# A change to a kernel

A Trainium2 kernel in Tile. Each change is traced through the code before it is run; then its result is given, and at the end why.

## The inputs

From the reference program:

~~~python
D_MODEL = 2048
BATCH = 1
SEQ = 512
DEPTH = 1
HEAD_DIM = 64
RWKV_WIDTH = 3 * D_MODEL // 8
POOL_WIDTH = D_MODEL // 4
SB_WIDTH = D_MODEL - RWKV_WIDTH - POOL_WIDTH
D_MIX = RWKV_WIDTH + POOL_WIDTH + SB_WIDTH
RWKV_HEADS = RWKV_WIDTH // HEAD_DIM
SB_HEADS = SB_WIDTH // HEAD_DIM
DECAY_RANK = 64
ICLR_RANK = 64
POOL_WINDOWS = (2, 4, 8, 16)
POOL_GROUPS = len(POOL_WINDOWS)
POOL_GROUP_WIDTH = POOL_WIDTH // POOL_GROUPS
SB_BLOCK = 128
RMS_EPS = 1e-6
GN_EPS = 64e-5
A_COLS = 4 * RWKV_WIDTH + DECAY_RANK + ICLR_RANK
B_COLS = 2 * POOL_WIDTH
C_COLS = 4 * SB_WIDTH
IN_COLS = A_COLS + B_COLS + C_COLS
kernel_name = "hymba_rwkv7_pool_stickbreak"
_first_inputs = setup_inputs
_narrow_inputs = setup_inputs
~~~

The reference program's inputs, by name, type and shape:

~~~text
x: float32 [1, 512, 2048]
norm_g: float32 [1, 2048]
w_in: float32 [1, 2048, 7296]
mu_a: float32 [1, 3200]
w_up: float32 [1, 64, 768]
w0: float32 [1, 768]
a_up: float32 [1, 64, 768]
a0: float32 [1, 768]
k_k: float32 [1, 768]
k_a: float32 [1, 768]
r_k: float32 [1, 12, 64]
gn_g: float32 [1, 768]
gn_b: float32 [1, 768]
pool_w: float32 [1, 4, 128, 128]
pool_scale: float32 [1, 512]
qn_g: float32 [1, 64]
kn_g: float32 [1, 64]
w_out: float32 [1, 2048, 2048]
~~~

## The kernel

This version passes the check below.

~~~python
import math
from contextlib import ExitStack, contextmanager
import concourse.bass as bass
import concourse.tile as tile
from concourse import mybir
from concourse._compat import with_exitstack
F32 = mybir.dt.float32
F32R = mybir.dt.float32r
AF = mybir.ActivationFunctionType
ALU = mybir.AluOpType
P = 128
D = 2048
T = 512
HD = 64
C = 64
NC_ = T // C
KT = D // P
NPAIR = 6
NPOOL = 4
WINDOWS = (2, 4, 8, 16)
RMS_EPS = 1e-6
GN_EPS = 64e-5
V_G = 0
V_MU = 16
V_W0 = 41
V_A0 = 47
V_KK = 53
V_KA = 59
V_RK = 65
V_GNG = 71
V_GNB = 77
V_PS = 83
V_QN = 87
V_KN = 88
NV = 89
K_ID = 0
K_ONE = 128
K_STRICT = 256
K_INCL = 320
K_ICNT = 384
K_UNIT = 448
NK = 449
NFIRST = 3
BANKS = {"pj": 2, "g": 3, "c": 2, "y": 1}
MARGIN = 2.5
TIGHT = 0.8
AHEAD = 300
EVACUATE = 25
DL = 4.0
SCAN = 150
TP = 16
def tile_order():
    tiles = [("wdad", 0)]
    for p in range(NPAIR):
        tiles += [("k", p), ("r", p)] if p == 0 else []
        tiles += [("cq", p), ("ck", p), ("cv", p), ("cg", p)]
        tiles += [("k", p + 1), ("r", p + 1)] if p + 1 < NPAIR else []
        tiles += [("v", p), ("ga", p)]
    for g in range(NPOOL):
        tiles += [("pu", g), ("pg", g)]
    return tiles
def tile_column(kind, i):
    rw, dec, pool = 768, 64, 512
    a_cols = 4 * rw + 2 * dec
    base = {
        "r": 0, "k": rw, "v": 2 * rw, "ga": 3 * rw, "wdad": 4 * rw,
        "pu": a_cols, "pg": a_cols + pool,
        "cq": a_cols + 2 * pool, "ck": a_cols + 2 * pool + rw,
        "cv": a_cols + 2 * pool + 2 * rw, "cg": a_cols + 2 * pool + 3 * rw,
    }[kind]
    return base + i * P
TILES = tile_order()
TILE_INDEX = {t: n for n, t in enumerate(TILES)}
MU_TILES = [t for t in TILES if t[0] in ("wdad", "k", "r", "v", "ga")]
MU_INDEX = {t: n for n, t in enumerate(MU_TILES)}
Y_TILE = {("a", i): i for i in range(6)} | {("b", i): 6 + i for i in range(4)} | {("c", i): 10 + i for i in range(6)}
Y_ORDER = [0, 1, 2, 3, 4, 10, 11, 12, 13, 14, 6, 7, 8, 9, 5, 15]
class Pace:
    def __init__(self):
        self.now = 0.0
        self.ready = {}
        self.read = {}
        self.busy = {"dve": [], "act": [], "pool": []}
        self.slots = {}
        self.queue = 0.0
        self.urgent = False
    @staticmethod
    def key(a):
        return a.tensor.name if hasattr(a, "tensor") else a.name
    @staticmethod
    def free(a):
        n = 1
        for e in a.shape[1:]:
            n *= e
        return n
    def place(self, eng, at, cost):
        q = self.busy[eng]
        i, t = 0, at
        for i, (b, e) in enumerate(q):
            if e <= t:
                continue
            if t + cost <= b:
                q.insert(i, (t, t + cost))
                break
            t = e
        else:
            q.append((t, t + cost))
        del q[:-80]
        return t + cost
    def cost(self, eng, f, out, ins):
        n = self.free(out)
        if eng == "act":
            return 0.2 + n * 0.00083
        if eng == "pool":
            if f in ("memset", "affine_select"):
                return 0.2 + n * 0.0015
            return 0.1 + n * 0.0031
        if f == "tensor_tensor_scan":
            n *= 2
        if f in ("tensor_scalar", "memset"):
            n *= 0.5
        return 0.165 + n * 0.00104
    read_psum = frozenset()
    def record(self, eng, f, out, ins):
        at = self.now
        for a in ins:
            at = max(at, self.ready.get(self.key(a), 0.0))
        if self.urgent:
            end = at + 0.9 + self.cost(eng, f, out, ins)
        else:
            end = self.place(eng, at, self.cost(eng, f, out, ins))
        self.ready[self.key(out)] = end + 0.12
        for a in ins:
            k = self.key(a)
            self.read[k] = max(self.read.get(k, 0.0), end)
    def matmul(self, out, lhsT, rhs):
        n = self.free(rhs)
        m = self.free(lhsT)
        if rhs.dtype == F32R:
            c = max(n / 2400.0 + 0.010, 0.19 * m / 128)
        else:
            c = max(4 * max(n, 64) / 2400.0, 0.214 if m > 64 else 0.1) * (0.6 if m <= 64 or rhs.shape[0] <= 64 else 1.0)
        self.now += c + 0.004
        self.ready[self.key(out)] = self.now + 0.28
    def transfer(self, out, src):
        at = max(self.now, self.ready.get(self.key(src), 0.0))
        if at < self.now + 1.0:
            at = self.queue = max(at, self.queue) + 0.45
        self.ready[self.key(out)] = at + DL
    def bank(self, tag, bufs, nm):
        q = self.slots.setdefault(tag, [])
        if len(q) >= bufs:
            q.remove(min(q, key=lambda k: self.read.get(k, 1e9)))
        q.append(nm)
    def bank_at(self, tag, bufs):
        q = self.slots.get(tag, [])
        if len(q) < bufs:
            return 0.0
        return min(self.read.get(k, 1e9) for k in q)
class Timed:
    def __init__(self, engine, eng, pace):
        self.engine, self.eng, self.pace = engine, eng, pace
    def __getattr__(self, f):
        call = getattr(self.engine, f)
        if f == "preload_act_table_set":
            return call
        def issue(*args, **kw):
            aps = [a for a in list(args) + list(kw.values()) if hasattr(a, "shape")]
            out = kw["out"] if "out" in kw else args[0]
            ins = [a for a in aps if a is not out]
            if f != "memset":
                self.pace.record(self.eng, f, out, ins)
            return call(*args, **kw)
        return issue
@with_exitstack
def hybrid_trunk_kernel(ctx: ExitStack, tc: tile.TileContext, x, xT, w_in, w_out, vecs, consts, up_w, pool_w, out):
    nc = tc.nc
    pace = Pace()
    pe = nc.tensor
    dve, act, pool = Timed(nc.vector, "dve", pace), Timed(nc.scalar, "act", pace), Timed(nc.gpsimd, "pool", pace)
    def dma(out, in_, queue=nc.sync):
        pace.transfer(out, in_)
        queue.dma_start(out=out, in_=in_)
    cp = ctx.enter_context(tc.tile_pool(name="cp", bufs=1))
    hp = ctx.enter_context(tc.tile_pool(name="hp", bufs=1))
    wp = ctx.enter_context(tc.tile_pool(name="wp", bufs=2))
    yp = ctx.enter_context(tc.tile_pool(name="yp", bufs=1))
    rp = ctx.enter_context(tc.tile_pool(name="rp", bufs=1))
    ap = ctx.enter_context(tc.tile_pool(name="ap", bufs=1))
    tp = ctx.enter_context(tc.tile_pool(name="tp", bufs=TP))
    dr = ctx.enter_context(tc.tile_pool(name="dr", bufs=2, space=bass.MemoryType.DRAM))
    ps = ctx.enter_context(tc.tile_pool(name="ps", bufs=1, space=bass.MemoryType.PSUM))
    uid = [0]
    def name(s):
        uid[0] += 1
        return f"{s}_{uid[0]}"
    TW = T + 16
    def tmpr(s="tr"):
        return tp.tile([P, TW], F32R, tag="t", name=name(s))[:, 0:T]
    def tmp(s="t", cols=T):
        return tp.tile([P, TW], F32, tag="t", name=name(s))[:, 0:cols]
    def bank(tag, s):
        t = ps.tile([P, 512], F32, tag=tag, bufs=BANKS[tag], name=name(s))
        pace.bank(tag, BANKS[tag], Pace.key(t))
        return t
    def pj():
        return bank("pj", "pj")
    def gb(s="g"):
        return bank("g", s)
    def cb(s="c"):
        return bank("c", s)
    vec = cp.tile([P, NV], F32, name="vec")
    dma(out=vec, in_=vecs)
    kon = cp.tile([P, NK], F32, name="kon")
    ident = kon[:, K_ID:K_ID + P]
    bone = kon[:, K_ONE:K_ONE + P]
    strict = kon[:, K_STRICT:K_STRICT + C]
    incl = kon[:, K_INCL:K_INCL + C]
    unit = kon[:, K_UNIT:K_UNIT + 1]
    ones_c = cp.tile([P, P], F32, name="ones_c")
    dve.memset(ones_c, 1.0)
    bone_r = cp.tile([P, P], F32R, name="bone_r")
    bmean_r = cp.tile([P, P], F32R, name="bmean_r")
    fresh = cp.tile([P, T], F32, name="fresh")
    pool.memset(fresh, 1.0)
    pool.memset(fresh[:, 0:T:C], 0.0)
    biases = cp.tile([P, 4], F32, name="biases")
    for i, b in enumerate((RMS_EPS, GN_EPS, -0.5, 0.0)):
        dve.memset(biases[:, i:i + 1], b)
    eps_rms, eps_gn, neg_half = biases[:, 0:1], biases[:, 1:2], biases[:, 2:3]
    nvec = cp.tile([P, 20], F32, name="nvec")
    def load_constants():
        dma(out=kon, in_=consts)
        dve.tensor_copy(out=bone_r, in_=bone)
        dve.tensor_scalar(bmean_r, bone, 1.0 / HD, None, ALU.mult)
        dve.tensor_scalar(nvec[:, 0:12], vec[:, V_W0:V_W0 + 12], -1.0, None, ALU.mult)
        dve.tensor_scalar(nvec[:, 13:19], vec[:, V_KA:V_KA + 6], -1.0, 1.0, ALU.mult, ALU.add)
        dve.tensor_scalar(nvec[:, 12:13], vec[:, V_QN:V_QN + 1], HD ** -0.5, None, ALU.mult)
    amr_flat = rp.tile([P, NC_ * 4 * C], F32, tag="amr", name="amr")
    amr = amr_flat.rearrange("p (c a t) -> p c a t", c=NC_, a=4)
    lt_flats = [rp.tile([P, NC_ * 2 * C], F32, tag=f"lt{i}", name=f"lt{i}") for i in range(2)]
    lts = [a.rearrange("p (c h t) -> p c h t", c=NC_, h=2) for a in lt_flats]
    hh = [hp.tile([P, T], F32R, tag=f"hh{k}", name=f"hh{k}") for k in range(KT)]
    hl = [hp.tile([P, T], F32R, tag=f"hl{k}", name=f"hl{k}") for k in range(KT)]
    rstd = cp.tile([P, T], F32, name="rstd")
    xsum = cp.tile([P, 2, 4], F32, name="xsum")
    warm = ps.tile([P, 512], F32, tag="pj", bufs=BANKS["pj"], name="warm")
    for _ in range(11):
        pe.matmul(warm[:, 0:P], ones_c, ones_c, start=True, stop=True)
    xk = []
    raw0 = {}
    KQ = 4
    for pl, tag, parts in ((ap, "q2", 1), (ap, "k2", 1), (ap, "w30", 1), (rp, "bk", 2), (rp, "bx", 4),
                           (rp, "uv", 2), (None, "amr", 3), (ap, "w20", 1), (ap, "w21", 1)):
        if pl is None:
            xt = amr_flat[:, 0:parts * T].rearrange("p (k t) -> p k t", k=parts)
        else:
            xt = pl.tile([P, parts, T], F32, tag=tag, bufs=2 if tag in ("bk", "bx") else 1, name=name("x"))
        k = len(xk)
        dma(out=xt, in_=xT[k:k + parts].rearrange("k p t -> p k t"))
        xk += [xt[:, i, :] for i in range(parts)]
        for n in range(NFIRST if len(xk) > 2 else 1):
            j = n if len(xk) > 2 else len(xk) - 1
            kq = 0 if len(xk) < 4 else (len(xk) - 1) // KQ
            if (kq, j) not in raw0:
                raw0[kq, j] = tmp("fr")
                dma(out=raw0[kq, j], in_=w_in[j, :, kq * KQ * P:(kq + 1) * KQ * P])
    def load_h(k):
        g = vec[:, V_G + k:V_G + k + 1]
        act.activation(hh[k], xk[k], AF.Copy, scale=g)
        dve.scalar_tensor_tensor(hl[k], xk[k], g, hh[k].bitcast(F32), ALU.mult, ALU.subtract)
    def row_sums():
        for i in range(8):
            xs = lt_flats[i % 2]
            dma(out=xs, in_=x[(i // 2) * P:(i // 2 + 1) * P, (i % 2) * (D // 2):(i % 2 + 1) * (D // 2)])
            act.activation(xs, xs, AF.Square, accum_out=xsum[:, i % 2, i // 2:i // 2 + 1])
    def newton_rsqrt(ms, eps, bias, t=None):
        y0 = tmp("y0")
        act.activation(y0, ms, AF.Ln, bias=bias)
        act.activation(y0, y0, AF.Exp, scale=-0.5)
        t = tmp("nt") if t is None else t
        act.activation(t, y0, AF.Square)
        dve.scalar_tensor_tensor(t, ms, eps, t, ALU.add, ALU.mult)
        act.activation(t, t, AF.Copy, scale=-0.5, bias=1.5)
        return y0, t
    def emit_rstd():
        rt = cp.tile([P, 3, 4], F32, name="rt")
        ms, y0, t = rt[:, 0, :], rt[:, 1, :], rt[:, 2, :]
        dve.tensor_tensor(ms, xsum[:, 0, :], xsum[:, 1, :], ALU.add)
        dve.tensor_scalar(ms, ms, 1.0 / D, RMS_EPS, ALU.mult, ALU.add)
        act.activation(y0, ms, AF.Ln)
        act.activation(y0, y0, AF.Exp, scale=-0.5)
        dve.tensor_tensor(t, y0, y0, ALU.mult)
        dve.tensor_tensor(t, ms, t, ALU.mult)
        dve.tensor_scalar(t, t, -0.5, 1.5, ALU.mult, ALU.add)
        dve.tensor_tensor(y0, y0, t, ALU.mult)
        dg = tmp("dg")
        for i in range(4):
            dve.tensor_scalar(dg[:, i * P:(i + 1) * P], ident, y0[:, i:i + 1], None, ALU.mult)
        rb = gb("rb")
        pe.matmul(rb, ones_c, dg, start=True, stop=True)
        dve.tensor_copy(out=rstd, in_=rb)
    tasks = []
    def mm(o, lhsT, rhs, start=True, stop=True):
        pe.matmul(o, lhsT, rhs, start=start, stop=stop)
        pace.matmul(o, lhsT, rhs)
    def transpose(o, src):
        pe.transpose(o, src, ident)
        pace.now += 0.11
        pace.ready[Pace.key(o)] = pace.now + 0.28
    def need(*tiles, tag=None, margin=MARGIN):
        def at():
            t = max([pace.ready.get(Pace.key(a), 0.0) for a in tiles] + [0.0])
            return margin + (max(t, pace.bank_at(tag, BANKS[tag])) if tag else t)
        return at
    def need2(*tiles):
        def at():
            q = pace.slots.get("g", [])
            t = max([pace.ready.get(Pace.key(a), 0.0) for a in tiles] + [0.0])
            free = sorted([pace.read.get(k, 1e9) for k in q] + [0.0] * (BANKS["g"] - len(q)))
            return MARGIN + max(t, free[1])
        return at
    @contextmanager
    def urgent():
        with tc.high_priority(offset=SCAN):
            pace.urgent = True
            yield
            pace.urgent = False
    def soon(*tiles):
        return need(*tiles, margin=-1.5)
    def spawn(gen):
        tasks.append([gen, lambda: 0.0])
    def pump(force=False):
        for t in list(tasks):
            while t in tasks and (force or t[1]() <= pace.now):
                try:
                    t[1] = next(t[0])
                except StopIteration:
                    tasks.remove(t)
                    break
                if t[1] is None:
                    t[1] = lambda: 0.0
                    break
    got = {}
    def split(src):
        h = tmpr("sh")[:, 0:src.shape[-1]]
        l = tmpr("sl")[:, 0:src.shape[-1]]
        act.copy(out=h, in_=src)
        dve.tensor_tensor(l, src, h.bitcast(F32), ALU.subtract)
        return h, l
    def block_sum(o, blocks, parts):
        mm(o, blocks, parts[0], True, False)
        mm(o, blocks, parts[1], False, True)
    HK = KT // 2
    def split_weights(src):
        raw = wp.tile([P, HK * P], F32, tag="raw", bufs=2, name=name("raw"))
        dma(out=raw, in_=src)
        wh = wp.tile([P, HK * P], F32R, tag="wh", name=name("wh"))
        wl = wp.tile([P, HK * P], F32R, tag="wl", name=name("wl"))
        act.copy(out=wh, in_=raw)
        dve.tensor_tensor(wl, raw, wh.bitcast(F32), ALU.subtract)
        return wh, wl
    def three(out_ps, ah, al, bh, bl, first, last):
        mm(out_ps, ah, bh, first, False)
        pump()
        mm(out_ps, ah, bl, False, False)
        pump()
        mm(out_ps, al, bh, False, last)
        pump()
    stream = []
    for n in range(NFIRST, len(TILES)):
        for half in range(2):
            stream.append(w_in[n, :, half * HK * P:(half + 1) * HK * P])
    first_out = len(stream)
    for n in range(4):
        for kk in range(KT // 2):
            stream.append(w_out[n, kk])
    fetched = {}
    def fetch(i):
        if i < len(stream) and i not in fetched:
            with tc.high_priority(offset=AHEAD if i > 1 else 60):
                fetched[i] = split_weights(stream[i])
    def weights(i):
        fetch(i)
        fetch(i + 1)
        return fetched.pop(i)
    def project(n):
        o = pj()
        for half in range(2):
            wh, wl = weights(2 * (n - NFIRST) + half)
            for j in range(HK):
                k = half * HK + j
                sl = slice(j * P, (j + 1) * P)
                three(o, wh[:, sl], wl[:, sl], hh[k], hl[k], k == 0, k == KT - 1)
        return o
    def scaled(o):
        u = tmp("u")
        with tc.high_priority(offset=EVACUATE):
            dve.tensor_tensor(u, o, rstd, ALU.mult)
        return u
    def shifted(o, n, dst=None):
        mu = vec[:, V_MU + MU_INDEX[TILES[n]]:V_MU + MU_INDEX[TILES[n]] + 1]
        u = tmp("u", T + 1)
        pool.memset(u[:, 0:1], 0.0)
        with tc.high_priority(offset=EVACUATE):
            dve.tensor_tensor(u[:, 1:], o, rstd, ALU.mult)
        d = tmp("d")
        pool.tensor_tensor(d, u[:, :T], u[:, 1:], ALU.subtract)
        s = dst if dst is not None else d
        dve.scalar_tensor_tensor(s, d, mu, u[:, 1:], ALU.mult, ALU.add)
        return s
    def sigmoid(src, bias=None, post=None):
        e = tmp("e")
        if bias is None:
            act.activation(e, src, AF.Exp, scale=-1.0)
        else:
            act.activation(e, src, AF.Exp, scale=-1.0, bias=bias)
        pool.tensor_scalar(e, e, 1e18, None, ALU.min)
        act.activation(e, e, AF.Ln, bias=1.0)
        if post is None:
            act.activation(e, e, AF.Exp, scale=-1.0)
        else:
            act.activation(e, e, AF.Exp, scale=-1.0, bias=post)
        return e
    yt = {}
    yd = {}
    def ytile(branch, i):
        n = Y_TILE[(branch, i)]
        yt[n] = yp.tile([P, T], F32, tag=f"y{branch}{i % 2}", name=f"y{n}")
        return yt[n]
    def put_away(branch, i):
        n = Y_TILE[(branch, i)]
        if n not in Y_ORDER[-2:]:
            yd[n] = dr.tile([P, T], F32, tag=f"y{n}", bufs=1, name=f"yd{n}")
            dma(out=yd[n], in_=yt.pop(n))
    def scratch(tag, s):
        return yp.tile([P, T], F32, tag=tag, name=name(s))
    def silu_into(dst, src):
        s = sigmoid(src)
        pool.tensor_tensor(dst, src, s, ALU.mult)
    wd2 = cp.tile([P, T], F32R, name="wd2")
    ad2 = cp.tile([P, T], F32R, name="ad2")
    lo, hi = slice(0, HD), slice(HD, P)
    quad = ((0, lo, hi), (1, hi, lo))
    B = 32
    def rwkv(p):
        col = lambda v: vec[:, v + p:v + p + 1]
        lt = lts[p % 2]
        while ("k", p) not in got or (p > 0 and not done.get(("inv", p - 1))):
            yield None
        ks = got.pop(("k", p))
        up = tmp("up", 2 * P)
        dma(out=up, in_=up_w[p])
        uph, upl = split(up)
        sq = tmp("sq")
        act.activation(sq, ks, AF.Square, scale=col(V_KK))
        sqp = split(sq)
        yield need(uph, upl, wd2, tag="g")
        dec = gb("dec")
        mm(dec, uph[:, 0:P], wd2, True, False)
        mm(dec, upl[:, 0:P], wd2, False, True)
        lam = sigmoid(dec, bias=nvec[:, p:p + 1], post=neg_half)
        yield need(ad2, tag="g")
        av = gb("av")
        mm(av, uph[:, P:2 * P], ad2, True, False)
        mm(av, upl[:, P:2 * P], ad2, False, True)
        a = sigmoid(av, bias=nvec[:, 6 + p:7 + p])
        yield need(*sqp, tag="g")
        ss = gb("ss")
        block_sum(ss, bone_r, sqp)
        rn = sq
        dve.tensor_scalar(rn, ss, 1e-24, None, ALU.max)
        act.activation(rn, rn, AF.Ln)
        act.activation(rn, rn, AF.Exp, scale=-0.5)
        yield soon(lam)
        c = tmp("c")
        dve.tensor_tensor_scan(c, fresh, lam, 0.0, ALU.mult, ALU.add)
        e = tmp("E", NC_ * (C + 1)).rearrange("p (c t) -> p c t", c=NC_)
        pool.memset(e[:, :, 0:1], 1.0)
        c3 = c.rearrange("p (c t) -> p c t", t=C)
        act.activation(e[:, :, 1:], c3, AF.Exp, scale=-1.0)
        ei = lam
        act.activation(ei, c, AF.Exp)
        ei3 = ei.rearrange("p (c t) -> p c t", t=C)
        ec = rp.tile([P, NC_], F32, tag="ec", bufs=2, name=name("ec"))
        pool.tensor_copy(out=ec, in_=e[:, :, C])
        yield soon(rn)
        kkn = rn
        dve.scalar_tensor_tensor(kkn, ks, col(V_KK), rn, ALU.mult, ALU.mult)
        kk3 = kkn.rearrange("p (c t) -> p c t", t=C)
        ba = c
        dve.tensor_tensor(ba, kkn, a, ALU.mult)
        ba3 = ba.rearrange("p (c t) -> p c t", t=C)
        kp = a
        act.activation(a, a, AF.Identity, scale=col(V_KA), bias=nvec[:, 13 + p:14 + p])
        dve.tensor_tensor(kp, a, ks, ALU.mult)
        kp3 = kp.rearrange("p (c t) -> p c t", t=C)
        while (p > 0 and not done.get(("mid", p - 1))) or (p > 1 and not done.get(("rwkv", p - 2))):
            yield None
        bk = rp.tile([P, NC_, 2, C], F32, tag="bk", bufs=2, name=name("bk"))
        for h, s, other in quad:
            dve.scalar_tensor_tensor(bk[s, :, h, :], ba3[s], -1.0, ei3[s], ALU.mult, ALU.mult)
            dve.tensor_tensor(bk[s, :, 1 - h, :], kp3[s], ei3[s], ALU.mult)
            dve.tensor_tensor(amr[s, :, h, :], kk3[s], e[s, :, 0:C], ALU.mult)
        while ("r", p) not in got:
            yield None
        rs = got.pop(("r", p))
        r3 = rs.rearrange("p (c t) -> p c t", t=C)
        dve.tensor_tensor(amr[:, :, 3, :], r3, e[:, :, 1:], ALU.mult)
        m1 = tmp("m1")
        bv = scratch(f"bv{p % 2}", "bv")
        dve.scalar_tensor_tensor(m1, rs, col(V_RK), kp, ALU.mult, ALU.mult)
        yield soon(rs)
        bx = rp.tile([P, NC_, 2, 2, C], F32, tag="bx", bufs=2, name=name("bx"))
        ms = strict.rearrange("p (o t) -> p o t", o=1)
        mi = incl.rearrange("p (o t) -> p o t", o=1)
        for half in range(2):
            cs = slice(4 * half, 4 * half + 4)
            yield need2(*([amr_flat, bk] if half == 0 else []))
            gs = [gb("gm"), gb("gm")]
            for j in range(4):
                cc = 4 * half + j
                for h, s, other in quad:
                    mm(gs[h][:, j * P:(j + 1) * P], bk[s, cc, :, :], amr[s, cc, h:4:3 - h, :])
            for h, s, other in quad:
                g4 = gs[h].rearrange("p (c a t) -> p c a t", c=4, a=2)
                dve.tensor_tensor(lt[s, cs, h, :], g4[s, :, 0, :], ms[s].to_broadcast([HD, 4, C]), ALU.mult)
                dve.tensor_tensor(amr[other, cs, h, :], g4[other, :, 0, :], ms[other].to_broadcast([HD, 4, C]), ALU.mult)
                dve.tensor_tensor(bx[:, cs, 1, h, :], g4[:, :, 1, :], mi.to_broadcast([P, 4, C]), ALU.mult)
        s1 = dr.tile([32, B, B], F32, tag="s1", name=name("s1"))
        s2 = dr.tile([32, B, B], F32, tag="s2", name=name("s2"))
        s1v = s1.rearrange("(c h b) s t -> s c h b t", h=2, b=2)
        s2v = s2.rearrange("(c h b) s t -> s c h b t", h=2, b=2)
        for h in range(2):
            for b in range(2):
                r0 = h * HD + b * B
                dma(out=s1v[:, :, h, b, :], in_=lt[r0:r0 + B, :, h, b * B:(b + 1) * B])
        for half in range(2):
            yield need(bk, tag="g")
            tr = gb("tr")
            for j in range(4):
                transpose(tr[:, j * P:(j + 1) * P], bk[:, 4 * half + j, :, :])
            act.copy(out=bx[:, 4 * half:4 * half + 4, 0, :, :], in_=tr.rearrange("p (c h t) -> p c h t", c=4, h=2))
        m1p = split(m1)
        yield need(*m1p, tag="g")
        bn = gb("bn")
        block_sum(bn, bone_r, m1p)
        act.copy(out=bv, in_=bn)
        nblk = rp.tile([P, B, B], F32, tag="bk", bufs=2, name=name("nblk"))
        xblk = tmp("xblk", 8 * B).rearrange("p (i t) -> p i t", t=B)
        s1r = s1.rearrange("k (i g) t -> g k i t", g=4)
        s2r = s2.rearrange("k (i g) t -> g k i t", g=4)
        for r in range(4):
            dma(out=nblk[r * B:(r + 1) * B], in_=s1)
        dma(out=xblk, in_=s1r)
        amt = rp.tile([P, NC_, P], F32, tag="bk", bufs=2, name=name("amt"))
        for half in range(2):
            yield need(amr_flat, tag="g")
            tr = gb("at")
            for j in range(4):
                transpose(tr[:, j * P:(j + 1) * P], amr[:, 4 * half + j, 0:2, :])
            act.copy(out=amt[:, 4 * half:4 * half + 4, :], in_=tr.rearrange("p (c t) -> p c t", c=4))
        yield soon(xblk)
        pr = tmp("pr")
        for j in range(1, B - 1):
            m = B - 1 - j
            ni = (j + 3) // 4
            prv = pr[:, :ni * m].rearrange("p (s t) -> p s t", t=m)
            dve.tensor_tensor(prv, xblk[:, 0:ni, j:j + 1].to_broadcast([P, ni, m]),
                              nblk[:, j:j + 1, j + 1:B].to_broadcast([P, ni, m]), ALU.mult)
            dve.tensor_tensor(xblk[:, 0:ni, j + 1:B], xblk[:, 0:ni, j + 1:B], prv, ALU.add)
            if j % 6 == 0:
                yield soon(xblk)
        for r in range(4):
            dve.memset(xblk.rearrange("p i t -> p (i t)")[r * B:(r + 1) * B, r:8 * B:B + 4], 1.0)
        dma(out=s2r, in_=xblk)
        for h in range(2):
            for b in range(2):
                r0 = h * HD + b * B
                dma(out=lt[r0:r0 + B, :, h, b * B:(b + 1) * B], in_=s2v[:, :, h, b, :])
        yield soon(lt)
        done[("inv", p)] = True
        xt = tmp("xt", NC_ * B)
        xt3 = xt.rearrange("p (c t) -> p c t", t=B)
        for h in range(2):
            dve.transpose(xt3[h * HD:h * HD + B], lt[h * HD:h * HD + B, :, h, 0:B])
        yield need(xt, tag="g")
        q1 = gb("q1")
        w1 = tmp("w1", NC_ * B)
        for cc in range(NC_):
            for h in range(2):
                r0 = h * HD
                mm(q1[r0 + B:r0 + 2 * B, cc * B:(cc + 1) * B], lt[r0:r0 + B, cc, h, B:C], xt3[r0:r0 + B, cc, :])
        for h in range(2):
            r0 = h * HD + B
            dve.tensor_copy(out=w1[r0:r0 + B, :], in_=q1[r0:r0 + B, :NC_ * B])
        yield need(w1, tag="g")
        q2 = gb("q2")
        for cc in range(NC_):
            for h in range(2):
                r0 = h * HD
                mm(q2[r0:r0 + B, cc * B:(cc + 1) * B], w1[r0 + B:r0 + C, cc * B:(cc + 1) * B], lt[r0 + B:r0 + C, cc, h, B:C])
        for h in range(2):
            r0 = h * HD
            dve.tensor_copy(out=lt[r0:r0 + B, :, h, B:C], in_=q2[r0:r0 + B, :NC_ * B].rearrange("p (c t) -> p c t", t=B))
        amx = rp.tile([P, NC_, P], F32, tag="bk", bufs=2, name=name("amx"))
        for half in range(2):
            yield need(lt, amt, tag="g")
            g = gb("am")
            for j in range(4):
                cc = 4 * half + j
                mm(g[:, j * P:(j + 1) * P], lt[:, cc, :, :], amt[:, cc, :])
            act.copy(out=amx[:, 4 * half:4 * half + 4, :], in_=g.rearrange("p (c t) -> p c t", c=4))
        for half in range(2):
            cs = slice(4 * half, 4 * half + 4)
            yield need2(amx, bx)
            gs = [gb("gh"), gb("gh")]
            for j in range(4):
                cc = 4 * half + j
                for h, s, other in quad:
                    mm(gs[h][:, j * P:(j + 1) * P], amx[s, cc, :], bx[s, cc, :, h, :])
            for h, s, other in quad:
                g4 = gs[h].rearrange("p (c a t) -> p c a t", c=4, a=2)
                dve.tensor_tensor(bx[other, cs, :, h, :], g4[other], bx[other, cs, :, h, :], ALU.add)
                dve.tensor_tensor(bx[s, cs, :, h, :], g4[s], amr[s, cs, 2:4, :], ALU.add)
        done[("mid", p)] = True
        while p > 0 and not done.get(("rwkv", p - 1)):
            yield None
        while ("v", p) not in got:
            yield None
        vs = got.pop(("v", p))
        dve.tensor_tensor(bv, bv, vs, ALU.mult)
        uv = rp.tile([P, NC_, 2, C], F32, tag="uv", name=name("uv"))
        yield need(vs, tag="g")
        vt = gb("vt")
        for j in range(4):
            transpose(vt[:, j * P:(j + 1) * P], vs[:, j * P:(j + 1) * P])
        vt4 = vt.rearrange("p (c h v) -> p c h v", c=4, h=2)
        for h, dst in ((0, hi), (1, lo)):
            for par, src in ((0, lo), (1, hi)):
                act.copy(out=uv[dst, par::2, h, :], in_=vt4[src, :, h, :])
        y = scratch("yc", "yc")
        for h, s, o in quad:
            pool.memset(uv[s, 0, h, :], 0.0)
        for cc in range(NC_):
            last = cc + 1 == NC_
            yield need(bx, uv, tag="y" if cc % 4 == 0 else None if last else "c", margin=TIGHT)
            if not last:
                sps = cb("s")
                mm(sps[:, 0:P], bx[:, cc, 0, :, :], uv[:, cc, :, :])
                with urgent():
                    for h, s, o in quad:
                        dve.tensor_scalar(uv[s, cc + 1, h, :], sps[s, h * C:(h + 1) * C], ec[s, cc:cc + 1], None, ALU.mult)
            if cc % 4 == 0:
                ybank = bank("y", "y")
            mm(ybank[:, (cc % 4) * P:(cc % 4 + 1) * P], uv[:, cc, :, :], bx[:, cc, 1, :, :])
            if cc % 4 == 3:
                y4 = ybank.rearrange("p (c h t) -> p c h t", c=4, h=2)
                yo = y[:, (cc - 3) * C:(cc + 1) * C].rearrange("p (c t) -> p c t", t=C)
                for h, s, o in quad:
                    act.copy(out=yo[s], in_=y4[s, :, h, :])
        done[("rwkv", p)] = True
        yp2 = split(y)
        yield need(*yp2, tag="g")
        mu = gb("mu")
        block_sum(mu, bmean_r, yp2)
        dve.tensor_tensor(y, y, mu, ALU.subtract)
        sq = tmp("sq")
        act.activation(sq, y, AF.Square)
        sqp = split(sq)
        yield need(*sqp, tag="g")
        var = gb("var")
        block_sum(var, bmean_r, sqp)
        act.activation(sq, var, AF.Ln, bias=eps_gn)
        act.activation(sq, sq, AF.Exp, scale=-0.5)
        dve.scalar_tensor_tensor(y, y, col(V_GNG), sq, ALU.mult, ALU.mult)
        dve.scalar_tensor_tensor(y, y, col(V_GNB), bv, ALU.add, ALU.add)
        gate = yt[Y_TILE[("a", p)]]
        dve.tensor_tensor(gate, y, gate, ALU.mult)
        put_away("a", p)
        done[("gn", p)] = True
    def attention(p):
        qk = []
        for kind, gain, slot in (("cq", nvec[:, 12:13], "aq"), ("ck", vec[:, V_KN:V_KN + 1], "ak")):
            while (kind, p) not in got:
                yield None
            raw = got.pop((kind, p))
            dst = scratch(slot, kind)
            sq = tmp("qs")
            act.activation(sq, raw, AF.Square)
            sqp = split(sq)
            yield need(*sqp, tag="g")
            ms = gb("qm")
            block_sum(ms, bmean_r, sqp)
            y0, t = newton_rsqrt(ms, RMS_EPS, eps_rms, sq)
            dve.scalar_tensor_tensor(raw, raw, gain, y0, ALU.mult, ALU.mult)
            dve.tensor_tensor(dst, raw, t, ALU.mult)
            qk.append(dst)
        q, k = qk
        yield need(q, k)
        kr = tmpr("kr")
        act.copy(out=kr, in_=k)
        klo = tmpr("klo")
        dve.tensor_tensor(klo, k, kr.bitcast(F32), ALU.subtract)
        head = []
        for h in range(2):
            s = slice(h * HD, (h + 1) * HD)
            other = hi if h == 0 else lo
            q2 = ap.tile([P, T], F32R, tag="q2", name=name("q2"))
            k2 = ap.tile([P, T], F32R, tag="k2", name=name("k2"))
            act.copy(out=q2[s, :], in_=q[s, :])
            dve.tensor_tensor(q2[other, :], q[s, :], q2[s, :].bitcast(F32), ALU.subtract)
            act.copy(out=k2[s, :], in_=k[s, :])
            act.copy(out=k2[other, :], in_=k[s, :])
            kl2 = ap.tile([P, T], F32R, tag="kl2", name=name("kl2"))
            pool.tensor_copy(out=kl2[s, :], in_=klo[s, :])
            pool.tensor_copy(out=kl2[other, :], in_=klo[s, :])
            blocks = {}
            for segs, width in ((((3, 0),), 512), (((2, 0), (0, 384)), 512), (((1, 0),), 256)):
                yield need(q2, k2, kl2, tag="g")
                z = gb("z")
                for i, off in segs:
                    mm(z[:, off:off + (i + 1) * P], q2[:, i * P:(i + 1) * P], k2[:, 0:(i + 1) * P], True, False)
                    mm(z[:, off:off + (i + 1) * P], q2[:, i * P:(i + 1) * P], kl2[:, 0:(i + 1) * P], False, True)
                d0 = segs[0][0] * P
                nd = len(segs)
                pat = [[0, nd], [-1, P]] if nd > 1 else [[-1, P]]
                diag = lambda t: t[:, d0:d0 + nd * P].rearrange("p (a t) -> p a t", a=nd) if nd > 1 else t[:, d0:d0 + P]
                w = ap.tile([P, width], F32, tag=f"w{segs[0][0]}{h}", name=name("w"))
                act.copy(out=w, in_=z[:, 0:width])
                pool.affine_select(out=diag(w), in_=diag(w), pattern=pat, compare_op=ALU.is_gt, fill=-1e5, base=0, channel_multiplier=1)
                n = ap.tile([P, 512], F32, tag="n", bufs=2, name=name("n"))[:, 0:width]
                m = ap.tile([P, 512], F32, tag="m", bufs=1, name=name("m"))[:, 0:width]
                act.activation(n, w, AF.Abs)
                act.activation(n, n, AF.Exp, scale=-1.0)
                act.activation(n, n, AF.Ln, bias=1.0)
                act.activation(m, w, AF.Relu)
                yield soon(n, m)
                for i, off in segs:
                    sg = slice(off, off + (i + 1) * P)
                    dve.tensor_tensor_scan(n[:, sg][:, ::-1], n[:, sg][:, ::-1], m[:, sg][:, ::-1], 0.0, ALU.add, ALU.add)
                dve.tensor_tensor(w, w, n, ALU.subtract)
                act.activation(w, w, AF.Exp)
                for i, off in segs:
                    for j in range(i + 1):
                        blocks[(i, j)] = w[:, off + j * P:off + (j + 1) * P]
            head.append(blocks)
            if h == 0:
                while ("cv", p) not in got:
                    yield None
                vs = got.pop(("cv", p))
                yield need(vs, tag="g", margin=MARGIN + 2.0)
                vt = ap.tile([P, 4, P], F32, tag="vt", name=name("vt"))
                vps = gb("vps")
                for j in range(4):
                    transpose(vps[:, j * P:(j + 1) * P], vs[:, j * P:(j + 1) * P])
                act.copy(out=vt, in_=vps.rearrange("p (j c) -> p j c", j=4))
        o = None
        for js, width in (((0,), 512), ((1, 3), 512), ((2,), 256)):
            parts = []
            for h in range(2):
                yield need(*head[h].values(), tag="g", margin=MARGIN + 2.0)
                tps = gb("wT")
                pos = {}
                off = 0
                for j in js:
                    pos[j] = slice(off, off + T - j * P)
                    for i in range(j, 4):
                        transpose(tps[:, off:off + P], head[h][(i, j)])
                        off += P
                home = {(0, 0): "q2", (0, 1): "k2", (1, 0): "kl2", (2, 0): "q2", (2, 1): "k2"}.get((js[0], h))
                wt = ap.tile([P, T], F32, tag=home, name=name("wt"))[:, 0:width] if home else tmp("wt", width)
                act.copy(out=wt, in_=tps[:, 0:width])
                parts.append(wt)
            yield need(*parts, vt, tag="g" if o is None else None)
            if o is None:
                o = gb("o")
            for j in js:
                for h, s in ((0, lo), (1, hi)):
                    mm(o[s, j * P:T], vt[:, j, s], parts[h][:, pos[j]], j == 0, j == 2)
        while ("cg", p) not in got:
            yield None
        y = yt[Y_TILE[("c", p)]]
        dve.tensor_tensor(y, o, y, ALU.mult)
        put_away("c", p)
        done[("att", p)] = True
    def pooling(g):
        while ("pu", g) not in got:
            yield None
        u = got.pop(("pu", g))
        win = WINDOWS[g]
        pw = tmp("pw", P)
        dma(out=pw, in_=pool_w[g])
        cur = u
        span = 1
        while span < win:
            nxt = tmp("psum", 16 + T)
            pool.memset(nxt[:, 0:16], 0.0)
            dve.tensor_tensor(nxt[:, 16:], cur[:, 16:], cur[:, 16 - span:16 + T - span], ALU.add)
            cur = nxt
            span *= 2
        d = tmp("pd")
        dve.scalar_tensor_tensor(d, cur[:, 16:], 1.0 / win, u[:, 16:], ALU.mult, ALU.subtract)
        edge = tp.tile([P, 16], F32, tag="edge", bufs=1, name=name("edge"))
        dve.tensor_tensor(edge[:, 0:win], cur[:, 16:16 + win], kon[:, K_ICNT + g * 16:K_ICNT + g * 16 + win], ALU.mult)
        dve.tensor_tensor(d[:, 0:win], edge[:, 0:win], u[:, 16:16 + win], ALU.subtract)
        while ("pg", g) not in got:
            yield None
        yield need(d, pw, tag="g")
        o = gb("po")
        mm(o, pw, d)
        y = yt[Y_TILE[("b", g)]] = got.pop(("pg", g))
        dve.scalar_tensor_tensor(y, o, vec[:, V_PS + g:V_PS + g + 1], y, ALU.mult, ALU.mult)
        put_away("b", g)
        done[("pool", g)] = True
    done = {}
    act.preload_act_table_set("natural_log_exp_and_others")
    def finish(n, o):
        kind, i = TILES[n]
        if kind == "wdad":
            wa = shifted(o, n)
            th = act.activation(wa[lo, :], wa[lo, :], AF.Tanh)
            with tc.issue_after(th.ins):
                act.preload_act_table_set("natural_log_exp_and_others")
            act.copy(out=wd2[lo, :], in_=wa[lo, :])
            dve.tensor_tensor(wd2[hi, :], wa[lo, :], wd2[lo, :].bitcast(F32), ALU.subtract)
            act.copy(out=ad2[hi, :], in_=wa[hi, :])
            dve.tensor_tensor(ad2[lo, :], wa[hi, :], ad2[hi, :].bitcast(F32), ALU.subtract)
        elif kind in ("k", "r", "v"):
            got[(kind, i)] = shifted(o, n)
        elif kind == "ga":
            silu_into(ytile("a", i), shifted(o, n))
        elif kind in ("cq", "ck", "cv"):
            got[(kind, i)] = scaled(o)
        elif kind == "cg":
            silu_into(ytile("c", i), scaled(o))
            got[(kind, i)] = True
        elif kind == "pu":
            u = tmp("pu", 16 + T)
            pool.memset(u[:, 0:16], 0.0)
            dve.tensor_tensor(u[:, 16:], o, rstd, ALU.mult)
            got[(kind, i)] = u
        else:
            u = scaled(o)
            silu_into(u, u)
            got[(kind, i)] = u
    spare = [rp.tile([P, 2, T], F32R, tag=t, bufs=2, name=name("first")) for t in ("bk",)] + [rp.tile([P, 4, T], F32R, tag="bx", bufs=2, name=name("first"))]
    def first_home(i):
        if i < 4:
            return spare[i // 2][:, i % 2, :]
        return yp.tile([P, T], F32R, tag=("ya0", "ya1", "yc0", "yc1", "aq", "ak", "bv0", "bv1")[i - 4], name=name("first"))
    first = [bank(("c", "c", "y")[n], "first") for n in range(NFIRST)]
    for kq in range(KT // KQ):
        parts = []
        for j in range(KQ):
            load_h(kq * KQ + j)
            if j < NFIRST:
                raw = raw0[kq, j]
                fh, fl = (first_home(6 * (kq % 2) + 2 * j + i) for i in range(2))
                act.copy(out=fh, in_=raw)
                dve.tensor_tensor(fl, raw, fh.bitcast(F32), ALU.subtract)
                parts.append((fh, fl))
        for j in range(KQ):
            k = kq * KQ + j
            for n in range(NFIRST):
                sl = slice(j * P, (j + 1) * P)
                three(first[n], parts[n][0][:, sl], parts[n][1][:, sl], hh[k], hl[k], k == 0, k == KT - 1)
    load_constants()
    with tc.high_priority(offset=100):
        row_sums()
    for h, s, other in quad:
        for i in range(2):
            pool.memset(lts[i][s, :, 1 - h, :], 0.0)
        one = ident[s, h * C:(h + 1) * C].rearrange("p (o t) -> p o t", o=1)
        pool.tensor_copy(out=amr[s, :, 2, :], in_=one.to_broadcast([C, NC_, C]))
    def begin():
        yield need(xsum, tag="g")
        emit_rstd()
        for n in range(NFIRST):
            finish(n, first[n])
    spawn(begin())
    for p in range(NPAIR):
        spawn(rwkv(p))
        spawn(attention(p))
    for g in range(NPOOL):
        spawn(pooling(g))
    ready = {n: ({"a": "gn", "b": "pool", "c": "att"}[br], i) for (br, i), n in Y_TILE.items()}
    yin = {}
    def load_y(i):
        if i < KT and i not in yin:
            n = Y_ORDER[i]
            while not done.get(ready[n]):
                pump(True)
            if n in yd:
                yin[i] = tmp("yin")
                dma(out=yin[i], in_=yd[n])
            else:
                yin[i] = yt[n]
    for n in range(NFIRST, len(TILES)):
        if n + 1 == len(TILES):
            for i in range(4):
                load_y(i)
        finish(n, project(n))
    yh, yl = {}, {}
    def split_y(i):
        for a in range(i, min(i + 5, KT - 2) if i < KT - 2 else KT):
            load_y(a)
        k = Y_ORDER[i]
        yh[k] = hp.tile([P, T], F32R, tag=f"hh{i}", name=f"yh{k}")
        yl[k] = hp.tile([P, T], F32R, tag=f"hl{i}", name=f"yl{k}")
        with tc.high_priority(offset=SCAN if i < 8 else 0):
            act.copy(out=yh[k], in_=yin[i])
            dve.tensor_tensor(yl[k], yin[i], yh[k].bitcast(F32), ALU.subtract)
    tags = ("pj", "pj", "g", "g", "g", "c", "c", "y")
    used = 0
    for nb in range(4):
        accs = []
        for tb in range(4):
            accs.append(bank(tags[used % 8], "oacc"))
            used += 1
        for i2 in range(KT // 2):
            if nb == 0:
                split_y(2 * i2)
                split_y(2 * i2 + 1)
            wh, wl = weights(first_out + nb * (KT // 2) + i2)
            for tb in range(4):
                ts_ = slice(tb * P, (tb + 1) * P)
                for i in (2 * i2, 2 * i2 + 1):
                    k = Y_ORDER[i]
                    sl = slice((i % 2) * 512, (i % 2) * 512 + 512)
                    three(accs[tb], yh[k][:, ts_], yl[k][:, ts_], wh[:, sl], wl[:, sl], i == 0, i == KT - 1)
        for tb in range(4):
            xr = tmp("xr")
            dma(out=xr, in_=x[tb * P:(tb + 1) * P, nb * 512:(nb + 1) * 512])
            dve.tensor_tensor(xr, accs[tb], xr, ALU.add)
            dma(out=out[tb * P:(tb + 1) * P, nb * 512:(nb + 1) * 512], in_=xr)
def _pack(inputs):
    import numpy as np
    f = {n: np.asarray(a) for n, a in inputs.items()}
    x = np.ascontiguousarray(f["x"][0])
    xT = np.ascontiguousarray(x.T).reshape(KT, P, T)
    w = f["w_in"][0]
    w_in = np.empty((len(TILES), P, KT, P), w.dtype)
    for n, (kind, i) in enumerate(TILES):
        c0 = tile_column(kind, i)
        w_in[n] = w[:, c0:c0 + P].reshape(KT, P, P).transpose(1, 0, 2)
    w_in = w_in.reshape(len(TILES), P, KT * P)
    wo = f["w_out"][0].reshape(KT, P, 4, 512)[Y_ORDER]
    w_out = np.ascontiguousarray(wo.reshape(KT // 2, 2, P, 4, 512).transpose(3, 0, 2, 1, 4)).reshape(4, KT // 2, P, 1024)
    vecs = np.zeros((P, NV), x.dtype)
    def put(at, v):
        v = np.asarray(v).reshape(-1, P)
        vecs[:, at:at + v.shape[0]] = v.T
    put(V_G, f["norm_g"][0])
    for n, (kind, i) in enumerate(MU_TILES):
        c0 = tile_column(kind, i)
        put(V_MU + n, f["mu_a"][0][c0:c0 + P])
    put(V_W0, f["w0"][0])
    put(V_A0, f["a0"][0])
    put(V_KK, f["k_k"][0])
    put(V_KA, f["k_a"][0])
    put(V_RK, f["r_k"][0])
    put(V_GNG, f["gn_g"][0])
    put(V_GNB, f["gn_b"][0])
    put(V_PS, f["pool_scale"][0])
    put(V_QN, np.tile(f["qn_g"][0], 2))
    put(V_KN, np.tile(f["kn_g"][0], 2))
    consts = np.zeros((P, NK), np.float32)
    i = np.arange(P)
    consts[:, K_ID:K_ID + P] = np.eye(P)
    consts[:, K_ONE:K_ONE + P] = (i[:, None] // HD) == (i[None, :] // HD)
    t = np.arange(C)
    consts[:, K_STRICT:K_STRICT + C] = (i[:, None] % C) < t[None, :]
    consts[:, K_INCL:K_INCL + C] = (i[:, None] % C) <= t[None, :]
    for g, win in enumerate(WINDOWS):
        consts[:, K_ICNT + 16 * g:K_ICNT + 16 * g + 16] = 1.0 / np.minimum(np.arange(1, 17), win)
    consts[:, K_UNIT] = 1.0
    ups = np.stack([np.tile(f[n][0], (2, 1)).reshape(P, NPAIR, P) for n in ("w_up", "a_up")], axis=2)
    up_w = ups.transpose(1, 0, 2, 3).reshape(NPAIR, P, 2 * P)
    return {
        "x": x, "xT": xT, "w_in": w_in, "w_out": w_out, "vecs": vecs, "consts": consts,
        "up_w": np.ascontiguousarray(up_w), "pool_w": np.ascontiguousarray(f["pool_w"][0]),
    }
def kernel(**inputs):
    import numpy as np
    import concourse.bacc as bacc
    from concourse.bass_utils import run_bass_kernel_spmd
    arrays = _pack(inputs)
    nc = bacc.Bacc("TRN2", target_bir_lowering=False, num_devices=1, dynamic_dma_scratch_size=1024)
    args = {}
    for n, a in arrays.items():
        args[n] = nc.dram_tensor(f"in_{n}", a.shape, mybir.dt.from_np(a.dtype), kind="ExternalInput").ap()
    out = nc.dram_tensor("out_0", (T, D), F32, kind="ExternalOutput").ap()
    with tile.TileContext(nc) as tc:
        hybrid_trunk_kernel(tc, *args.values(), out)
    r = run_bass_kernel_spmd(nc, [{f"in_{n}": a for n, a in arrays.items()}], core_ids=[0])
    return np.asarray(r.results[0]["out_0"]).reshape(1, T, D)
~~~

## The check

Each version is built for the chip and then run in the instruction-level simulator with its race detector on. The run must end, and the outputs must be finite and agree with the reference within bounds. A version can fail by a data race, a semaphore race, a deadlock, NaN or inf, wrong values, a read of memory that it has not written, or a refusal by the build. The simulator fills memory that was never written with NaN and refuses most reads of bytes that still belong to an earlier tile. Tile gives a tile its slot at its first write; tiles of one tag take their slots in the order in which the code first writes them, while other ready work may be reordered; a deadlock over slots is found when the kernel is built.

## Change 1, to the kernel above

~~~diff
--- before.py
+++ after.py
@@ -47,6 +47,7 @@
 AHEAD = 300
 EVACUATE = 25
 DL = 4.0
+QUICK = 1.0
 SCAN = 150
 TP = 16
 def tile_order():
@@ -313,12 +314,12 @@
             t = max([pace.ready.get(Pace.key(a), 0.0) for a in tiles] + [0.0])
             return margin + (max(t, pace.bank_at(tag, BANKS[tag])) if tag else t)
         return at
-    def need2(*tiles):
+    def need2(*tiles, margin=MARGIN):
         def at():
             q = pace.slots.get("g", [])
             t = max([pace.ready.get(Pace.key(a), 0.0) for a in tiles] + [0.0])
             free = sorted([pace.read.get(k, 1e9) for k in q] + [0.0] * (BANKS["g"] - len(q)))
-            return MARGIN + max(t, free[1])
+            return margin + max(t, free[1])
         return at
     @contextmanager
     def urgent():
@@ -582,30 +583,33 @@
         done[("inv", p)] = True
         xt = tmp("xt", NC_ * B)
         xt3 = xt.rearrange("p (c t) -> p c t", t=B)
-        for h in range(2):
-            dve.transpose(xt3[h * HD:h * HD + B], lt[h * HD:h * HD + B, :, h, 0:B])
-        yield need(xt, tag="g")
+        with urgent():
+            for h in range(2):
+                dve.transpose(xt3[h * HD:h * HD + B], lt[h * HD:h * HD + B, :, h, 0:B])
+        yield need(xt, tag="g", margin=QUICK)
         q1 = gb("q1")
         w1 = tmp("w1", NC_ * B)
         for cc in range(NC_):
             for h in range(2):
                 r0 = h * HD
                 mm(q1[r0 + B:r0 + 2 * B, cc * B:(cc + 1) * B], lt[r0:r0 + B, cc, h, B:C], xt3[r0:r0 + B, cc, :])
-        for h in range(2):
-            r0 = h * HD + B
-            dve.tensor_copy(out=w1[r0:r0 + B, :], in_=q1[r0:r0 + B, :NC_ * B])
-        yield need(w1, tag="g")
+        with urgent():
+            for h in range(2):
+                r0 = h * HD + B
+                dve.tensor_copy(out=w1[r0:r0 + B, :], in_=q1[r0:r0 + B, :NC_ * B])
+        yield need(w1, tag="g", margin=QUICK)
         q2 = gb("q2")
         for cc in range(NC_):
             for h in range(2):
                 r0 = h * HD
                 mm(q2[r0:r0 + B, cc * B:(cc + 1) * B], w1[r0 + B:r0 + C, cc * B:(cc + 1) * B], lt[r0 + B:r0 + C, cc, h, B:C])
-        for h in range(2):
-            r0 = h * HD
-            dve.tensor_copy(out=lt[r0:r0 + B, :, h, B:C], in_=q2[r0:r0 + B, :NC_ * B].rearrange("p (c t) -> p c t", t=B))
+        with urgent():
+            for h in range(2):
+                r0 = h * HD
+                dve.tensor_copy(out=lt[r0:r0 + B, :, h, B:C], in_=q2[r0:r0 + B, :NC_ * B].rearrange("p (c t) -> p c t", t=B))
         amx = rp.tile([P, NC_, P], F32, tag="bk", bufs=2, name=name("amx"))
         for half in range(2):
-            yield need(lt, amt, tag="g")
+            yield need(lt, amt, tag="g", margin=QUICK)
             g = gb("am")
             for j in range(4):
                 cc = 4 * half + j
@@ -613,16 +617,17 @@
             act.copy(out=amx[:, 4 * half:4 * half + 4, :], in_=g.rearrange("p (c t) -> p c t", c=4))
         for half in range(2):
             cs = slice(4 * half, 4 * half + 4)
-            yield need2(amx, bx)
+            yield need2(amx, bx, margin=QUICK)
             gs = [gb("gh"), gb("gh")]
             for j in range(4):
                 cc = 4 * half + j
                 for h, s, other in quad:
                     mm(gs[h][:, j * P:(j + 1) * P], amx[s, cc, :], bx[s, cc, :, h, :])
-            for h, s, other in quad:
-                g4 = gs[h].rearrange("p (c a t) -> p c a t", c=4, a=2)
-                dve.tensor_tensor(bx[other, cs, :, h, :], g4[other], bx[other, cs, :, h, :], ALU.add)
-                dve.tensor_tensor(bx[s, cs, :, h, :], g4[s], amr[s, cs, 2:4, :], ALU.add)
+            with urgent():
+                for h, s, other in quad:
+                    g4 = gs[h].rearrange("p (c a t) -> p c a t", c=4, a=2)
+                    dve.tensor_tensor(bx[other, cs, :, h, :], g4[other], bx[other, cs, :, h, :], ALU.add)
+                    dve.tensor_tensor(bx[s, cs, :, h, :], g4[s], amr[s, cs, 2:4, :], ALU.add)
         done[("mid", p)] = True
         while p > 0 and not done.get(("rwkv", p - 1)):
             yield None
~~~

### Trace

1. The diff in order.
   - Hunk 1 adds the module constant `QUICK = 1.0`.
   - Hunk 2 gives `need2` a keyword `margin=MARGIN` and returns `margin + max(t, free[1])`.
   - Hunk 3a wraps the two `dve.transpose` calls (into `xt`, tag "t") in `urgent()`. The yield before `q1` (PSUM tag "g") takes margin 1.0.
   - Hunk 3b wraps the copies `q1` to `w1` (tag "t"). The yield before `q2` takes 1.0.
   - Hunk 3c wraps the copies `q2` to `lt[r0:r0 + B, :, h, B:C]`. The yield before each "am" bank takes 1.0.
   - Hunk 4 passes 1.0 to `need2(amx, bx)` and wraps the four DVE adds into `bx`.
   - No shape, index, tag, bufs value or semaphore is edited.

2. Names. `QUICK` stands at module level beside `DL` and is read only inside the generator at run time. `need2` has another caller, `need2(*([amr_flat, bk] if half == 0 else []))`, which takes the default 2.5 and so behaves as before. `margin` is used in the closure `at` as a plain float. This closes.

3. Can `urgent()` leak across a yield of the generator? It sets `pace.urgent = True` inside `tc.high_priority(offset=SCAN)` and clears it after its body. The four new bodies hold only loops of `dve.` calls, and each `yield need(...)` is outdented after the with block. No other task is therefore emitted under the raised priority, and the flag is False at each yield.

4. What does the flag change? In `record`, `end = at + 0.9 + self.cost(...)` replaces `place`, and then `ready` and `read` are set as usual. For a transpose into `xt`, `free(out)` is 8*32 = 256, so the cost is about 0.165 + 0.266 = 0.43 and the modelled end is about at + 1.33. `pace` only decides when `pump` resumes a generator. A wrong estimate moves emission and leaves the dependencies between instructions as they are. No data read rests on `pace`.

5. Does an earlier resume let a matmul read `xt` before the transposes? The transposes write `xt3[0:32]` for h=0 and `xt3[64:96]` for h=1. The matmuls read `xt3[r0:r0 + B, cc, :]` with r0 = 0 and 64, for cc = 0, a middle 4 and the last 7, which are the same rows. The transposes are emitted first, so a read-after-write edge is recorded whatever the margin. The unwritten rows 32..63 and 96..127 are read by no line.

6. `q1` and `w1`. The matmuls write q1 partitions 32:64 and 96:128, columns cc*32 to (cc+1)*32: 0:32 at cc=0 and 224:256 at cc=7. The copies read `q1[r0:r0 + B, :NC_ * B]` with r0 = 32 and 96, columns 0:256. That is exactly what was written. `w1` gets those rows, and the `q2` matmuls read `w1[r0 + B:r0 + C]`, rows 32:64 and 96:128. NaN has no entry here.

7. Can a raised DVE copy into `lt` overtake the readers of the old contents? The copies write `lt[r0:r0 + B, :, h, B:C]`. The q1 matmuls read `lt[r0:r0 + B, cc, h, B:C]`, the same bytes, and are emitted earlier. That is a write-after-read edge, and the data chain q1 to w1 to q2 to this copy also puts all sixteen q1 matmuls before it. A priority picks among ready work only, so a copy with open edges is not ready. The four DMAs that fill the diagonal 32x32 blocks of `lt` touch other blocks, or are ordered by the tracked writes. Later `mm(g..., lt[:, cc, :, :], amt[:, cc, :])` follows in code and waits for the copies.

8. PSUM banks. While DVE reads q1, can TensorE write that bank? The next "g" tile has its own bank, since there are three slots, and q1's slot is released only after its accessors. The Trainium skill's PSUM page says that two engines in one bank and quadrant at once raise a collision. Here the matmuls into one q tile and the copies out of it are joined by data edges. For "gh", each bank gets four 128-column blocks from TensorE before DVE reads it through `g4`. The row-tile hazard on that page concerns matmuls of different row tiles into one bank. In q1, h=0 uses rows 0:32 and output 32:64, while h=1 uses rows 64:96 and output 96:128: different quadrants of that bank, which the page's collision condition excludes. The change does not move these operands.

9. The `bx` adds. For h=0, s=0:64 and other=64:128. The first writes `bx[other, cs, :, 0, :]` in place and the second writes `bx[s, cs, :, 0, :]` from `g4[s]` and `amr[s, cs, 2:4, :]`. The gh matmuls read `bx[s, cc, :, h, :]` before the overwrite: h=0 reads rows 0:64 and h=1 reads rows 64:128 of h-index 1. The add into `bx[s]` needs the bank that those matmuls filled, so it comes after. Half 0 covers chunks 0..3 and half 1 chunks 4..7, which are disjoint. The values are unchanged.

10. Does raised priority disturb the first-write order on tag "t" (16 slots)? `xt` and `w1` are now first written inside high priority. First writes within one tag keep code order, so a raised first write waits behind earlier tiles of "t" and cannot take their slot. `scaled` and `shifted` likewise first-write or fill "t" tiles under raised priority. The other wrapped outputs, `lt` and `bx`, were written long before.

11. Could the shifted emission order exhaust the slots? On "bk" (2 bufs) the order bk, nblk, amt, amx within a pair is fixed by code, and the next pair's `bk` waits for `done[("mid", p - 1)]`, set after all uses of amx. On "g", q1, q2 and am each have their readers emitted before the next yield, and the two gh tiles have theirs in the same step, so an attention `o` held across yields leaves two slots. On "t", `xt` lives from its transposes to the q1 matmuls and `w1` from its copies to the q2 matmuls, one yield apart in each case. Shorter margins shorten those intervals. The interleaving with attention and projection does move, and the total of live "t" tiles at each trip depends on `pace`, so it cannot be counted exactly here. This is the one residual.

12. Semaphores and engines. No explicit wait or increment is written; Tile generates them. Every wrapped instruction was on VectorE before and keeps its operands, so the legality of PSUM reads and partition starts is the same. The `lt` and xt transposes remain 32-row blocks.

13. Weighing. Nothing certain was found. The riskiest new access is the raised in-place add into `bx`, closed by the data edge through `gs[h]`; next is the shifted emission on tag "t", where lifetimes shrink. A pass is forecast, with a small remainder for a slot deadlock.

Verdict before the run: it passes the check (chance of passing: 86 in 100).

### Result

The version deadlocked.

~~~text
DeadlockException: Deadlock detected!
Tile kl2_767_4638 (needed by I-4639, InstTensorCopy from kernel.py::174) is waiting for a slot of tag 'kl2' of pool 'ap' (bufs=1); all of that tag's slots are held by kl2_685_4162.
Tile w_712_4311 (needed by I-4312, InstTensorCopy from kernel.py::174) is waiting for a slot of tag 'w30' of pool 'ap' (bufs=1); all of that tag's slots are held by w_525_3187.
Tile w_722_4355 (needed by I-4356, InstTensorCopy from kernel.py::174) is waiting for a slot of tag 'w20' of pool 'ap' (bufs=1); all of that tag's slots are held by w_537_3249.
Tile bn_725_4369 (needed by I-4370, InstMatmult from kernel.py::306) is waiting for a slot of tag 'g' of pool 'ps' (bufs=3); all of that tag's slots are held by o_610_3735, z_711_4308, z_721_4350.
Tile pj_757_4578 (needed by I-4585, InstMatmult from kernel.py::306) is waiting for a slot of tag 'pj' of pool 'ps' (bufs=2); all of that tag's slots are held by pj_717_4330, pj_739_4448.
Tile wh_769_4649 (needed by I-4651, InstTensorCopy from kernel.py::174) is waiting for a slot of tag 'wh' of pool 'wp' (bufs=2); all of that tag's slots are held by wh_751_4539, wh_759_4581.
Tile raw_782_4759 (needed by I-4760, InstDMACopy from kernel.py::184) is waiting for a slot of tag 'raw' of pool 'wp' (bufs=2); all of that tag's slots are held by raw_768_4647, raw_775_4703.
If the tiles on a line above must be live at the same time, raise bufs= for their tag or give some of them another tag.
  line 999, in kernel: with tile.TileContext(nc) as tc:
~~~

## Trying a fix

`bn_725` is first in line for `g`, held by `o_610`, `z_711` and `z_721`. Copies of the two scores into `w_712` and `w_722` wait for `w30` and `w20`, held by an earlier attention's `w_525` and `w_537`. Those end only after its remaining `wT` transposes, which must come after `bn_725` in `g`; `o_610` awaits the same products. That is a cycle. The older task waits for `wT` with margin `MARGIN + 2.0` = 4.5, the next pair's `z` only 2.5, and no gate orders the pairs. The `QUICK` margins and `urgent()` shift the modelled clock, so likely exposed this; no single line is pinned. The `kl2`, `pj`, `wh` and `raw` lines are likely consequences. A repair can order the pairs: a gate before `kr` covers every `ap` tag.

~~~diff
--- before.py
+++ after.py
@@ -703,4 +703,6 @@
             qk.append(dst)
         q, k = qk
+        while p > 0 and not done.get(("att", p - 1)):
+            yield None
         yield need(q, k)
         kr = tmpr("kr")
~~~

Every `wT` and the last read of `o` are now emitted before the next pair's `kr`, `q2` or `z`, so no `z` can wait behind an unemitted release. The gate cannot circle: the earlier pair needs only `cv` and `cg`, projected before the next `cq`. The later start keeps `cv` in one of the 16 `t` slots longer and moves the emission again, so another slot deadlock on `t` is the main remaining risk. A pass is likelier. Chance of passing: 75 in 100.

The patched version deadlocked.

~~~text
DeadlockException: Deadlock detected!
Tile mu_1312_7864 (needed by I-7865, InstMatmult from kernel.py::306) is waiting for a slot of tag 'g' of pool 'ps' (bufs=3); all of that tag's slots are held by o_1236_7396, oacc_1281_7649, oacc_1282_7650.
Tile wh_1333_8022 (needed by I-8024, InstTensorCopy from kernel.py::174) is waiting for a slot of tag 'wh' of pool 'wp' (bufs=2); all of that tag's slots are held by wh_1327_7946, wh_1330_7984.
Tile raw_1346_8100 (needed by I-8101, InstDMACopy from kernel.py::184) is waiting for a slot of tag 'raw' of pool 'wp' (bufs=2); all of that tag's slots are held by raw_1332_8020, raw_1343_8070.
If the tiles on a line above must be live at the same time, raise bufs= for their tag or give some of them another tag.
  line 1001, in kernel: with tile.TileContext(nc) as tc:
~~~

### A second try, on top of the first

The first cycle is gone; another now shows. It may have been hidden, or brought on by the gate's later start. `mu_1312` heads the line for `g`, whose three slots hold `o_1236`, `oacc_1281` and `oacc_1282`. `tags` gives the first four accumulators `pj`, `pj`, `g`, `g`. Both `oacc` tiles end only after all 16 k-tiles, the last two being pair 5's `a` and `c` outputs, emitted while the accumulators are open. `mu` belongs to that `a` output; `o` likely awaits `wT` transposes queued behind `mu`. No slot can come free. The `wh` and `raw` lines follow from the stalled products. A repair can leave one `g` slot beside `o`. Moving one first-block accumulator to `c` does so; that tag keeps a slot for the scan, and `y` stays free.

~~~diff
--- before.py
+++ after.py
@@ -919,5 +919,5 @@
             act.copy(out=yh[k], in_=yin[i])
             dve.tensor_tensor(yl[k], yin[i], yh[k].bitcast(F32), ALU.subtract)
-    tags = ("pj", "pj", "g", "g", "g", "c", "c", "y")
+    tags = ("pj", "pj", "g", "c", "g", "g", "c", "y")
     used = 0
     for nb in range(4):
~~~

The first block now holds two `pj`, one `g` and one `c`; beside `o` one `g` slot stays for `mu`, `var` and `wT`, each read before its task asks for another. The second block takes two `g`, one `c` and one `y`, so two blocks still fill the eight banks. The scan, if unfinished, cycles through one `c` slot. A paired `gh` meeting one free slot, or pressure on `t`, remains a smaller risk. Chance of passing: 82 in 100.

The patched version passed the check.

The pass confirms the gate and the new `tags` order together; the gate alone met the second cycle, the `tags` order was not run without the gate, and the patched version was not run on a chip. The patch cures both cycles and keeps every line of the change. It no longer lets a pair's scores be emitted before the earlier pair's output is done: waiting for `done[("att", p - 1)]` exceeds the last `wT`.

## Why change 1 failed

The slot rule decides, from the check's text: tiles of one tag are first written in code order, and `pump` makes that order from `pace`. When a tile waits for a slot of its tag, at least one tile that holds such a slot must be able to end without anything that waits behind that tile. The second run adds that accumulators held over all k-tiles of an output block must leave a slot for the tasks that the block still awaits. Before the change, pacing alone protected both places. Which shortened margin or `urgent()` block tipped it was not run separately.

On a chip. The build stops while the instructions are being ordered, so no program exists and nothing reaches a chip.

The trace in hindsight. Step 11 went wrong. It says that an attention `o` held across yields "leaves two slots" on "g" and counts emitted readers as readers that can run. For `z` the reader is a copy into `w`, whose tag has one slot, and the trace followed only `o` from `attention`. Finding no gate between pairs would have shown that an emission shift can close a cycle. Step 4's "leaves the dependencies between instructions as they are" overlooks that emission order is also slot order. Steps 11 and 13 put the residual on slots with tag "t" in mind, which neither message names, and step 13 drew comfort from shrinking lifetimes, though those of `w` depend on the interleaving. No step asked what the output loop's `oacc` banks leave for unfinished tasks, which the patched version had to settle too.

To carry over. When a change moves the moments at which cooperating generators emit code, check for each tile held across a yield whether another generator, or the main loop, can fill the remaining slots of its tag with tiles whose release needs something that the first generator still has to free or produce. An emitted reader does not free a slot until it has run, and it cannot run until its own output has a slot.
